# A change to a kernel

A Trainium2 kernel in Tile. Each change is traced through the code before it is run; then its result is given, and at the end why.

## The inputs

From the reference program:

~~~python
D_MODEL = 1024
BATCH = 1
SEQ = 256
DEPTH = 1
D_MIX = D_MODEL
RET_HEADS = 4
RET_DK = 128
RET_DV = 128
RET_CHUNK = 128
NSA_HEADS = 8
NSA_KV_GROUPS = 2
NSA_HPG = NSA_HEADS // NSA_KV_GROUPS
NSA_DH = 64
CMP_LEN = 32
CMP_STRIDE = 16
CMP_HID = 256
SEL_BLOCK = 64
SEL_TOPN = 16
WINDOW = 512
Q_BLOCK = 128
FORCED_SCORE = 1e9
ROPE_THETA = 10000.0
PEER_HEADS = 8
PEER_NKEYS = 128
PEER_EXPERTS = PEER_NKEYS * PEER_NKEYS
PEER_TOPK = 16
PEER_DQ = 256
PEER_DHALF = PEER_DQ // 2
PEER_TOK_BLOCK = 128
NORM_EPS = 1e-6
KV_COLS = NSA_KV_GROUPS * NSA_DH
IN_SPLITS = (RET_HEADS * RET_DK, RET_HEADS * RET_DK, RET_HEADS * RET_DV, RET_HEADS * RET_DV,
             NSA_HEADS * NSA_DH, KV_COLS, KV_COLS, KV_COLS, KV_COLS, KV_COLS, KV_COLS,
             NSA_HEADS * 3)
IN_COLS = sum(IN_SPLITS)
kernel_name = "hymba_retention_nsa_peer_block"
_drawn_inputs = setup_inputs
def setup_inputs(seed: int = 0) -> dict:
    key = jax.random.key(seed)
    ks = jax.random.split(key, 24)
    L = DEPTH
    def nrm(k, shape, s):
        return jax.random.normal(k, shape, jnp.float32) * s
    return {
        "x": nrm(ks[0], (BATCH, SEQ, D_MODEL), 1.0),
        "c": nrm(ks[1], (BATCH, D_MODEL), 1.0),
        "w_ada": nrm(ks[2], (L, D_MODEL, 6 * D_MODEL), 0.5 * D_MODEL ** -0.5),
        "b_ada": nrm(ks[3], (L, 6 * D_MODEL), 0.02),
        "g_norm_mix": 1.0 + nrm(ks[4], (L, D_MODEL), 0.02),
        "w_in": nrm(ks[5], (L, D_MODEL, IN_COLS), D_MODEL ** -0.5),
        "pe_cmp_k": nrm(ks[6], (L, CMP_LEN, NSA_DH), 0.1),
        "pe_cmp_v": nrm(ks[7], (L, CMP_LEN, NSA_DH), 0.1),
        "w_cmp_k1": nrm(ks[8], (L, CMP_LEN * NSA_DH, CMP_HID), (CMP_LEN * NSA_DH) ** -0.5),
        "b_cmp_k1": nrm(ks[9], (L, CMP_HID), 0.02),
        "w_cmp_k2": nrm(ks[10], (L, CMP_HID, NSA_DH), CMP_HID ** -0.5),
        "w_cmp_v1": nrm(ks[11], (L, CMP_LEN * NSA_DH, CMP_HID), (CMP_LEN * NSA_DH) ** -0.5),
        "b_cmp_v1": nrm(ks[12], (L, CMP_HID), 0.02),
        "w_cmp_v2": nrm(ks[13], (L, CMP_HID, NSA_DH), CMP_HID ** -0.5),
        "w_out": nrm(ks[14], (L, D_MIX, D_MODEL), D_MIX ** -0.5),
        "g_norm_ffn": 1.0 + nrm(ks[15], (L, D_MODEL), 0.02),
        "w_peer_q": nrm(ks[16], (L, D_MODEL, PEER_HEADS * PEER_DQ), D_MODEL ** -0.5),
        "peer_subkeys": nrm(ks[17], (L, PEER_HEADS, 2, PEER_NKEYS, PEER_DHALF), PEER_DHALF ** -0.5),
        "peer_down": nrm(ks[18], (L, PEER_EXPERTS, D_MODEL), D_MODEL ** -0.5),
        "peer_up": nrm(ks[19], (L, PEER_EXPERTS, D_MODEL), PEER_HEADS ** -0.5),
        "g_norm_final": 1.0 + nrm(ks[20], (D_MODEL,), 0.02),
    }
def setup_inputs(seed=0):
    import zlib
    import numpy as np
    out = dict(_drawn_inputs(seed))
    spreads = {}
    factors = {'b_ada': 3.115,
     'g_norm_mix': 7.646,
     'pe_cmp_k': 8.0,
     'pe_cmp_v': 7.506,
     'w_cmp_k1': 3.452,
     'b_cmp_k1': 8.0,
     'w_cmp_k2': 3.434,
     'b_cmp_v1': 40.92,
     'g_norm_ffn': 6.632,
     'g_norm_final': 8.257}
    for name, (base, spread) in spreads.items():
        noise = np.random.default_rng([zlib.crc32(name.encode()), seed]).standard_normal(out[name].shape)
        drawn = base * np.exp(spread * noise) if base else spread * noise
        out[name] = __import__('jax').numpy.asarray(drawn.astype(out[name].dtype))
    for name, factor in factors.items():
        out[name] = (out[name] * factor).astype(out[name].dtype)
    return out
~~~

## The kernel

This version passes the check below. Parts that the changes do not touch are left out, as marked.

~~~python
import math
from contextlib import ExitStack
import numpy as np
import concourse.bass as bass
import concourse.tile as tile
from concourse import mybir
from concourse.masks import make_identity
import concourse._compat as _compat
def _warn_once_fixed(msg, *args, **kwargs):
    pass
_compat.warn_once_per_call_stack = _warn_once_fixed
_compat.log.warn_once_per_call_stack = _warn_once_fixed
try:
    bass.log.warn_once_per_call_stack = _warn_once_fixed
except Exception:
    pass
F32 = mybir.dt.float32
F32R = mybir.dt.float32r
BF = mybir.dt.bfloat16
F16 = mybir.dt.float16
I32 = mybir.dt.int32
U32 = mybir.dt.uint32
AF = mybir.ActivationFunctionType
ALU = mybir.AluOpType
AX = mybir.AxisListType
PSUM = bass.MemoryType.PSUM
DRAM = bass.MemoryType.DRAM
P = 128
T = 256
D = 1024
KC = D // P
EPS = 1e-6
NEG = -1e30
TINY = float(np.finfo(np.float32).tiny)
NT = 128
WSC = 32768.0
RAW = 3
HB = 4
LB = 4
PRAW = 3
CQ = 1.7
CD = 1.15
GATE = 28
EARLY = 5
NF1 = 3
NF2 = 1
FAFTER = False
SPL = 1
CT = 1.1
AFTER = ("top",)
NCAND = 50
CAND = [(0, 0, 1, 16), (16, 1, 2, 8), (24, 2, 3, 5), (29, 3, 4, 4), (33, 4, 5, 3), (36, 5, 8, 2), (42, 8, 16, 1)]
def build(tc, I, out, dbg=None, stop=None):
    nc = tc.nc
    dbg = dbg or {}
    es = ExitStack()
    order = {"on": set()}
    class Ordered:
        def __init__(self, eng, name):
            self.eng, self.name = eng, name
        def __getattr__(self, name):
            fn = getattr(self.eng, name)
            def call(*a, **kw):
                i = fn(*a, **kw)
                if self.name in order["on"]:
                    tc.stamp_issue_order_token(i.ins, "start")
                return i
            return call
    V, S, G, PE = Ordered(nc.vector, "V"), Ordered(nc.scalar, "S"), nc.gpsimd, Ordered(nc.tensor, "PE")
    Q = Ordered(nc.sync, "Q")
    uid = [0]
    def mk(pool, shape, dt, tag, bufs=None):
        uid[0] += 1
        kw = {} if bufs is None else {"bufs": bufs}
        return pool.tile(list(shape), dt, tag=tag, name=f"{tag}_{uid[0]}", **kw)
    def dump(name, ap):
        if name in dbg:
            nc.gpsimd.dma_start(dbg[name], ap)
    def f(t):
        return t.bitcast(F32)
    pers = es.enter_context(tc.tile_pool(name="pers", bufs=1))
    stream = es.enter_context(tc.tile_pool(name="stream", bufs=3))
    psp = {}
    NB = {"S": 2, "T": 2, "C": 2, "O": 2, "acc": 4, "dn": 2, "w": 2}
    def psum_pool(name):
        if "es" in psp:
            psp["es"].close()
        psp["es"] = ExitStack()
        psp["p"] = psp["es"].enter_context(tc.tile_pool(name=name, bufs=1, space=PSUM, reuse_waits="tile"))
    psum_pool("ps1")
    dpool = es.enter_context(tc.tile_pool(name="dpool", bufs=1, space=DRAM))
    def bank(tag):
        return mk(psp["p"], (P, 512), F32, tag, bufs=NB[tag])
    ident = mk(pers, (P, P), F32, "ident")
    make_identity(nc, ident)
    x2d = mk(dpool, (P, 2, D), F32, "x2d")
    ga2d = mk(dpool, (1, D), F32, "ga2d")
    csd = mk(dpool, (1, D), F32, "csd")
    raws, splits, last = {}, {}, {}
    def load(key, src, shape=(P, D)):
        tag, bufs = {"A": ("rawA", 2), "B": ("rawB", 2), "wk": ("praw", PRAW), "wv": ("praw", PRAW)}.get(key[0], ("raw", RAW))
        r = mk(stream, (P, D), F32, tag, bufs=bufs)
        n = int(np.prod(shape[1:]))
        v = r[:, :n]
        if len(shape) == 3:
            v = v.rearrange("p (a b) -> p a b", a=shape[1])
        last["load"] = Q.dma_start(v, src)
        raws[key] = (r, n)
    def split(key, n=None):
        r, n = raws.pop(key)
        h = mk(stream, (P, D), F32R, "H", bufs=HB)
        l = mk(stream, (P, D), F32R, "L", bufs=LB)
        S.activation(h[:, :n], r[:, :n], AF.Copy)
        last["L"] = V.tensor_tensor(l[:, :n], r[:, :n], f(h[:, :n]), op=ALU.subtract)
        splits[key] = (h, l)
    def mm(o, a, b, start, stop):
        PE.matmul(o, a, b, start=start, stop=stop)
    def mm3(o, aH, aL, bH, bL, start, stop):
        PE.matmul(o, aH, bH, start=start, stop=False)
        PE.matmul(o, aH, bL, start=False, stop=False)
        PE.matmul(o, aL, bH, start=False, stop=stop)
    def rstd_of(pool, ss, n, inv, tag):
        v = mk(pool, (P, n), F32, tag + "v")
        V.tensor_scalar(v, ss, inv, EPS, op0=ALU.mult, op1=ALU.add)
# ... lines 125 to 129 left out
        V.tensor_tensor(t, y, y, op=ALU.mult)
        V.tensor_tensor(t, t, v, op=ALU.mult)
        V.tensor_scalar(t, t, -0.5, 1.5, op0=ALU.mult, op1=ALU.add)
        V.tensor_tensor(y, y, t, op=ALU.mult)
        return y
    def rstd_pair(pool, sa, sb, tag, between=lambda: None):
        u = mk(pool, (P, 1), F32, tag + "v")
        if sb is None:
            V.tensor_scalar(u, sa, D * EPS, None, op0=ALU.add)
        else:
            V.scalar_tensor_tensor(u, sa, sb, epsd, op0=ALU.add, op1=ALU.add)
        s = mk(pool, (P, 1), F32, tag + "s")
        S.activation(s, u, AF.Sqrt, scale=1.0 / D)
# ... lines 143 to 146 left out
        V.scalar_tensor_tensor(t, y, u, y, op0=ALU.mult, op1=ALU.mult)
# ... lines 148 to 150 left out
    pp = pre.enter_context(tc.tile_pool(name="pp", bufs=1))
    early = ExitStack()
    pe_ = early.enter_context(tc.tile_pool(name="pe", bufs=1))
    wk = early.enter_context(tc.tile_pool(name="wk", bufs=2))
# ... lines 155 to 158 left out
    def table(func, dep=None):
        t = mk(pers, (P, 1), F32, "tinyo", bufs=2)
        S.activation(t, tiny if dep is None else dep, func, scale=0.0)
    order["on"] = {"V", "S", "PE", "Q"}
    table(AF.Tanh)
# ... lines 164 to 169 left out
    for tt in range(2):
        Q.dma_start(xn[:, tt, :], I["x"][tt * P:(tt + 1) * P, :])
    adar = {}
    def load_ada(j):
        r = mk(pp, (P, D), F32, "adaraw", bufs=4)
        Q.dma_start(r, I["wadaT"][j])
        adar[j] = r
    load_ada(KC)
    load_ada(0)
    def row_bcast(dst, src, c0, tag="S", copy=lambda o, i: S.activation(o, i, AF.Copy)):
        for hf in range(2):
            b = bank(tag)
            for q in range(4):
                j = c0 + hf * 4 + q
                mm(b[:, q * P:(q + 1) * P], src[:, j:j + 1].to_broadcast([P, P]), ident, True, True)
            copy(dst[:, hf * 512:(hf + 1) * 512], b)
    cs = mk(pp, (P, D), F32, "cs")
    th = mk(pp, (P, KC), F32, "th")
    S.activation(th, ccol, AF.Tanh, scale=0.5)
    V.scalar_tensor_tensor(th, th, 1.0, ccol, op0=ALU.add, op1=ALU.mult)
# ... lines 190 to 192 left out
    late_copy = []
    row_bcast(cs, th, 0, "O", lambda o, i: late_copy.append((o, i)))
    V.tensor_copy(*late_copy[0])
    acc = mk(pers, (P, 48), F32, "acc")
    mod = mk(pers, (P, 48), F32, "mod")
    mcol = mk(pp, (P, 2, KC), F32, "mcol")
    def ada(j):
        if j not in adar:
            load_ada(j)
        w = adar.pop(j)
        V.scalar_tensor_tensor(w, w, 0.5, cs, op0=ALU.mult, op1=ALU.mult, accum_out=acc[:, j:j + 1])
    def ada_mod(a, b):
        V.tensor_tensor(mod[:, a:b], acc[:, a:b], badaT[:, a:b], op=ALU.add)
    def ada_m(n, a, b):
        s0 = (1 if n == 0 else 4) * KC
        V.scalar_tensor_tensor(mcol[:, n, a:b], mod[:, s0 + a:s0 + b], 1.0, gcols[:, n, a:b], op0=ALU.add, op1=ALU.mult)
    rest = [2 * KC + k for k in range(KC)] + [4 * KC + k for k in range(KC)] + [3 * KC + k for k in range(KC)]
    def filler(n=1):
        for _ in range(n):
            if rest:
                with (tc.issue_after(last["L"].ins) if FAFTER else ExitStack()):
                    ada(rest.pop(0))
    ss = mk(pp, (P, 2), F32, "ss")
    xT = mk(pe_, (P, KC, T), F32, "xT")
    for tt in range(2):
        xq = mk(stream, (P, D), F32, "praw", bufs=PRAW)
# ... lines 219 to 228 left out
    V.tensor_tensor(t1, r1, r1, op=ALU.mult)
    V.scalar_tensor_tensor(t1, t1, -0.5, v1, op0=ALU.mult, op1=ALU.mult)
    V.scalar_tensor_tensor(r1, t1, 1.5, r1, op0=ALU.add, op1=ALU.mult)
    dg1 = []
    for tt in range(2):
        dg = mk(pe_, (P, P), F32, f"dg1{tt}")
        V.tensor_scalar(dg, ident, r1[:, tt:tt + 1], None, op0=ALU.mult)
        dg1.append(dg)
    table(AF.Tanh, s1[:, 0:1])
    def x_product(i):
        b = bank("OC"[i // 2]).rearrange("p (a b) -> p a b", a=2)
        for kk in range(2):
            k = 2 * i + kk
            for tt in range(2):
                mm(b[:, kk, tt * P:(tt + 1) * P], xn[:, tt, k * P:(k + 1) * P], dg1[tt], True, True)
        return b
    def x_copy(i, b):
        S.activation(xT[:, 2 * i:2 * i + 2, :], b, AF.Copy)
# ... lines 247 to 252 left out
    NCB = 792
    def load_k(k):
        for j in (KC + k, k):
            if j not in adar:
                load_ada(j)
        load(("A", k), I["win_A"][k])
        load(("B", k), I["win_B"][k], (P, NCB))
    def m_col(k):
        V.tensor_scalar(mcol[:, 0, k:k + 1], acc[:, KC + k:KC + k + 1], gcols[:, 0, k:k + 1], gb[:, k:k + 1],
                        op0=ALU.mult, op1=ALU.add)
    highs = {}
    def a_high(k):
        r, _ = raws.pop(("A", k))
        h = mk(stream, (P, D), F32R, "H", bufs=HB)
        S.activation(h, r, AF.Copy)
        highs[k] = (r, h)
# ... lines 269 to 300 left out
        V.tensor_tensor(aL, ra, f(aH), op=ALU.subtract)
# ... lines 302 to 331 left out
    G.affine_select(negv, negv, pattern=[[0, 4], [-1, P]], compare_op=ALU.is_ge, fill=NEG, base=0,
                    channel_multiplier=1)
    G.tensor_copy(negm, negv)
    def rope(dst, src, tab, tt, nh, dh, v=0):
        ro = mk(wk, (P, 2, 512), F32, "sq", bufs=2)
        t1, t2 = ro[:, 0, :], ro[:, 1, :]
# ... lines 338 to 352 left out
    def c_split(c, i):
        if ("C", c, i) not in raws:
            load(("C", c, i), I["win_C"][c, i])
        split(("C", c, i))
# ... lines 357 to 371 left out
    def rope_r(src, tt):
        rn = mk(wk, (P, 512), F32, "rn", bufs=3)
        rope(rn, src, ropeR, tt, 4, 128)
        return rn
    def rope_rT(dst, rn, tt):
        b = bank("T")
        for q in range(4):
            PE.transpose(b[:, q * P:(q + 1) * P], rn[:, q * P:(q + 1) * P], ident)
        S.activation(dst[:, :, tt * P:(tt + 1) * P], b.rearrange("p (a b) -> p a b", a=4), AF.Copy)
    def kn_rope(tt):
        rope(kn[:, tt, :], pk[tt][:, :384], ropeN, tt, 6, 64)
        S.activation(vcn[:, tt, :], pk[tt][:, 384:], AF.Copy)
# ... lines 384 to 387 left out
    for tt in range(2):
# ... lines 389 to 434 left out
    for tt in range(2):
# ... lines 436 to 446 left out
    for tt in range(2):
# ... lines 448 to 453 left out
    def compress(kv):
        pe_t, b1_t, w2_t = cmpc[kv]
        b = bank("O")
        for tt in range(2):
# ... lines 458 to 463 left out
        for s in range(2):
            rows = slice(s * 64, (s + 1) * 64)
            bv = b[rows, :].rearrange("p (g t) -> p g t", g=2)
            for g in range(2):
                src = bv[:, g, s:s + 1]
                src = bass.AP(tensor=src.tensor, offset=src.offset, ap=[list(src.ap[0]), [2, 16], [16, 15]])
                V.tensor_tensor(blk[rows, :, g, :], src, pe_t[rows, :, None].to_broadcast([64, 16, 15]), op=ALU.add)
        b = bank("O")
        for i in range(4):
            key = ("w" + kv, i)
            load(key, I["w" + kv + "1"][:, i * 4:i * 4 + 4, :], (P, 4, 256))
            r, _ = raws.pop(key)
            for q in range(4):
                mm(b[:30, :256], blk[:, i * 4 + q].rearrange("p a b -> p (a b)"), r[:, q * 256:(q + 1) * 256],
# ... lines 478 to 488 left out
        V.tensor_tensor(w, u, u, op=ALU.mult)
        V.tensor_scalar(w, w, 0.044715, 1.0, op0=ALU.mult, op1=ALU.add)
        V.tensor_tensor(w, w, u, op=ALU.mult)
        S.activation(w, w, AF.Tanh, scale=math.sqrt(2.0 / math.pi))
        V.tensor_scalar(w, w, 1.0, 0.5, op0=ALU.add, op1=ALU.mult)
        V.tensor_tensor(hid, w, u, op=ALU.mult)
        b = bank("O")
        if kv == "k":
# ... lines 497 to 499 left out
            for g in range(2):
                rows = slice(g * 64, (g + 1) * 64)
                S.activation(kcT[rows, g, :15], b[rows, :15], AF.Copy)
        else:
            vc = mk(wk, (16, P), F32, "vc", bufs=1)
            for g in range(2):
# ... lines 506 to 513 left out
    compress("v")
    dump("kcT", kcT)
    dump("vblk", vblk)
    mixNH = mk(pp, (P, 4, T), F32R, "mixNH")
    mixNL = mk(pp, (P, 4, T), F32R, "mixNL")
    mixRH = mk(pp, (P, 4, T), F32R, "mixRH")
    mixRL = mk(pp, (P, 4, T), F32R, "mixRL")
    def cmp_softmax(tt):
# ... lines 522 to 526 left out
        V.tensor_tensor(s, b[:, :P].rearrange("p (h c) -> p h c", h=8),
                        cmask[:, tt, 0:1, :].to_broadcast([P, 8, 16]), op=ALU.add)
        m = mk(wk, (P, 8), F32, "cs_m")
        V.tensor_reduce(m, s, axis=AX.X, op=ALU.max)
        V.tensor_tensor(s, s, m[:, :, None].to_broadcast([P, 8, 16]), op=ALU.subtract)
        S.activation(s, s, AF.Exp)
        V.tensor_tensor(s, s, cmask[:, tt, 1:2, :].to_broadcast([P, 8, 16]), op=ALU.mult)
        V.tensor_reduce(m, s, axis=AX.X, op=ALU.add)
        V.tensor_scalar(m, m, TINY, None, op0=ALU.max)
        V.reciprocal(m, m)
        V.tensor_tensor(m, m, gate[:, tt, :, 0], op=ALU.mult)
        pc = mk(wk, (P, 8, 32), F32, "cs_p", bufs=1)
        G.memset(pc, 0.0)
        V.tensor_tensor(pc[:, :, :16], s, m[:, :, None].to_broadcast([P, 8, 16]), op=ALU.mult)
        b = bank("T")
        for g in range(2):
# ... lines 543 to 546 left out
    def attn_unit(tt, p):
        res = []
        heads = (0, 1)
        mx = mk(wk, (P, 4), F32, "a_mx", bufs=3)
        sm = mk(wk, (P, 4), F32, "a_sm", bufs=3)
# ... lines 552 to 554 left out
        if tt == 0:
# ... lines 556 to 558 left out
            mm(b, identb, negm.rearrange("p a b -> p (a b)"), False, True)
            V.tensor_reduce(mx, b.rearrange("p (a b) -> p a b", a=4), axis=AX.X, op=ALU.max, negate=True)
            bs = [b, b]
        else:
            for g in heads:
                b = bank("S")
                o = b.rearrange("p (a b) -> p a b", a=2)
                mm(b, qT[:, p, tq], keys[:, g].rearrange("p a b -> p (a b)"), True, False)
                mm(o[:, :, P:], identb, negm[:, :2, :], False, True)
                V.tensor_reduce(mx[:, g * 2:(g + 1) * 2], o, axis=AX.X, op=ALU.max, negate=True)
                bs.append(b)
        w = P * (tt + 1)
        for g in heads:
            pr = mk(wk, (P, 2, T), F32, "a_pr", bufs=7)
            for br in range(2):
                src = bs[g][:, g * 256 + br * P:g * 256 + br * P + P] if tt == 0 else bs[g][:, br * T:(br + 1) * T]
                S.activation(pr[:, br, :w], src, AF.Exp, bias=mx[:, g * 2 + br:g * 2 + br + 1],
                             accum_out=sm[:, g * 2 + br:g * 2 + br + 1])
            prs.append(pr)
        V.reciprocal(sm, sm)
        V.tensor_tensor(sm.rearrange("p (g b) -> p g b", g=2), sm.rearrange("p (g b) -> p g b", g=2),
                        gate[:, tt, p::4, 1:3], op=ALU.mult)
        for g in heads:
            for br in range(2):
                S.activation(prs[g][:, br, :w], prs[g][:, br, :w], AF.Copy,
# ... lines 584 to 591 left out
            S.activation(pT[:, :n, :], b[:, :n * P].rearrange("p (a b) -> p a b", a=n), AF.Copy)
            res.append(pT)
        return res
    def attn_pv(tt, p, res, pcT, ob):
        n = 2 * (tt + 1)
        for i in range(n + 1):
            for g in range(2):
                o = ob[g * 64:(g + 1) * 64, p * P:(p + 1) * P]
                if i < n:
                    br, m = i // (tt + 1), i % (tt + 1)
                    mm(o, vs[:, m, br * P + g * 64:br * P + (g + 1) * 64], res[g][:, i, :], i == 0, False)
                else:
                    mm(o, vblk[:, p, g * 64:(g + 1) * 64], pcT[:, g, :], False, True)
    def to_mix(mH, mL, tt, b):
        bv = b.rearrange("p (a b) -> p a b", a=4)
        tq = slice(tt * P, (tt + 1) * P)
        a = S.activation(mH[:, :, tq], bv, AF.Copy)
        b = V.tensor_tensor(mL[:, :, tq], bv, f(mH[:, :, tq]), op=ALU.subtract)
        return a, b
    def nsa(tt):
        pcT = cmp_softmax(tt)
        ob = bank("O")
        for p in range(4):
            res = attn_unit(tt, p)
            attn_pv(tt, p, res, pcT, ob)
        to_mix(mixNH, mixNL, tt, ob)
    decay = mk(pe_, (P, 4, T), F32, "xT")
    Q.dma_start(decay, I["decay"])
    sT = mk(pe_, (P, 4, T), F32, "sT")
    sT1 = mk(pe_, (P, 4, P), F32, "sT1")
    for hd in range(4):
        b = bank("S")
        mm(b[:, :T], krT[:, hd, :P], qrT[:, hd, :], True, True)
        mm(b[:, T:T + P], krT[:, hd, P:], qrT[:, hd, P:], True, True)
        V.tensor_tensor(sT[:, hd, :], b[:, :T], decay[:, hd, :], op=ALU.mult)
        V.tensor_tensor(sT1[:, hd, :], b[:, T:T + P], decay[:, hd, :P], op=ALU.mult)
    nsa(0)
    nsa(1)
    rv = mk(pe_, (P, 2, 512), F32, "rv")
    prv = half(1, lambda i: None, NF1)
    for tt in range(2):
        S.activation(rv[:, tt, :], prv[tt], AF.Copy)
    yns = []
    for tt in range(2):
        mv = mk(wk, (P, 4, 2), F32, "mv")
        b = bank("O")
        for hd in range(4):
            o = b[:, hd * P:(hd + 1) * P]
            vh = slice(hd * P, (hd + 1) * P)
            if tt == 0:
                mm(o, sT[:, hd, :P], rv[:, 0, vh], True, True)
            else:
                mm(o, sT[:, hd, P:T], rv[:, 0, vh], True, False)
                mm(o, sT1[:, hd, :], rv[:, 1, vh], False, True)
        for hd in range(4):
# ... lines 647 to 653 left out
        for hd in range(4):
            vh = slice(hd * P, (hd + 1) * P)
            V.tensor_scalar(yn[:, vh], b[:, vh], mv[:, hd, 0:1], ry[:, hd:hd + 1], op0=ALU.subtract, op1=ALU.mult)
        yns.append(yn)
    prg = half(2, lambda i: None, NF2)
    for tt in range(2):
        sg = mk(wk, (P, 512), F32, "sg", bufs=2)
        yn = yns[tt]
        S.activation(sg, prg[tt], AF.Tanh, scale=0.5)
        V.scalar_tensor_tensor(sg, sg, 1.0, prg[tt], op0=ALU.add, op1=ALU.mult)
        V.scalar_tensor_tensor(yn, yn, 0.5, sg, op0=ALU.mult, op1=ALU.mult)
        dump(f"ret{tt}", yn)
        b = bank("T")
        for q in range(4):
# ... lines 668 to 671 left out
    wop = pre.enter_context(tc.tile_pool(name="wo", bufs=1, reuse_waits="tile"))
    wos = []
    for k in range(KC):
        load(("wout", k), I["wout"][k])
        r, _ = raws.pop(("wout", k))
        h = mk(wop, (P, D), F32R, f"woH{k}")
        l = mk(wop, (P, D), F32R, f"woL{k}")
        S.activation(h, r, AF.Copy)
        V.tensor_tensor(l, r, f(h), op=ALU.subtract)
        wos.append((h, l))
        filler()
    filler(99)
# ... lines 684 to 693 left out
    for tt in range(2):
        tq = slice(tt * P, (tt + 1) * P)
        xm = [mk(wop, (P, 512), F32, "xm", bufs=3) for _ in range(2)]
        cuts = (0, 512, 1024) if tt == 0 else (0, 512, 768, 1024)
        for j, (c0, c1) in enumerate(zip(cuts, cuts[1:])):
            hs = slice(c0, c1)
            b = bank("CCO"[j])[:, :c1 - c0]
            for i, k in enumerate((4, 5, 6, 7, 0, 1, 2, 3)):
                mH, mL = (mixRH, mixRL) if k < 4 else (mixNH, mixNL)
                h, l = wos[k]
                for n, (a, w) in enumerate(((mH, h), (mH, l), (mL, h))):
# ... lines 705 to 714 left out
        V.tensor_scalar(dg, ident, y, t, op0=ALU.mult, op1=ALU.mult)
        bs = [bank("T"), bank("T")]
        if tt:
            for hf in range(2):
                s4 = mod[:, 3 * KC + hf * 4:3 * KC + hf * 4 + 4]
                mm(bs[hf].rearrange("p (a b) -> p a b", a=4), ident, s4[:, :, None].to_broadcast([P, 4, P]), True, False)
        for hf, b in enumerate(bs):
            ks = slice(hf * 4, hf * 4 + 4)
            for q in range(4):
                mm(b[:, q * P:(q + 1) * P], xm[hf][:, q * P:(q + 1) * P], dg, not tt, not tt or q == 3)
            bv = b.rearrange("p (a b) -> p a b", a=4)
            if tt:
# ... lines 727 to 729 left out
            for q in range(4):
                k = hf * 4 + q
                S.activation(h2H[:, k, tq], bv[:, q, :], AF.Identity, bias=shift[k])
                V.scalar_tensor_tensor(h2L[:, k, tq], bv[:, q, :], shift[k], f(h2H[:, k, tq]), op0=ALU.add,
                                       op1=ALU.subtract)
    dump("x2", xn)
    dump("h2T", f(h2H))
    spill = nc.gpsimd.dma_start(x2d, xn)
    behind.close()
    for i in range(3):
        load(("wq", i), I["wq"][i])
    pre.close()
    if stop == "prefix":
        Q.dma_start(out[0:P, :], f(h2H).rearrange("p a b -> p (a b)")[:, :D])
        psp["es"].close()
        es.close()
        return
    psum_pool("ps3")
    gt = es.enter_context(tc.tile_pool(name="gt", bufs=2, reuse_waits="tile"))
    vlo = es.enter_context(tc.tile_pool(name="vlo", bufs=1, reuse_waits="tile"))
    vls = mk(vlo, (P, (NT // 2 + 4) * T), F32, "VL")
    VL = vls[:, :NT // 2 * T].rearrange("p (a b) -> p a b", a=NT // 2)
    small = vls[:, NT // 2 * T:]
    late = ExitStack()
    tabs = late.enter_context(tc.tile_pool(name="tabs", bufs=1, side="right", reuse_waits="tile"))
    tks = ExitStack()
    tk = tks.enter_context(tc.tile_pool(name="tk", bufs=1, side="right", reuse_waits="tile"))
    WG = 4
    tab = small[:, :T].bitcast(F16).rearrange("p (a b) -> p a b", a=2)
    tabw = small[:, T:T + T // 2].bitcast(F16)
    tabl = small[:, 2 * T:3 * T]
    iow = small[:, 3 * T:4 * T].bitcast(F16).rearrange("p (a b) -> p a b", b=WG)
    subT = mk(tk, (P, 16, P), F32, "subT")
    ioi = mk(tk, (P, P, WG), I32, "ioi")
    with tc.issue_after(spill.ins):
        nc.gpsimd.dma_start(subT, I["subT"])
        G.iota(ioi, pattern=[[1, P], [0, WG]], base=0, channel_multiplier=0)
    V.tensor_copy(iow, ioi)
    ioj = mk(tk, (P, NCAND, 16), BF, "ioj")
    V.tensor_copy(ioj, ioi[:, :NCAND, 0:1].to_broadcast([P, NCAND, 16]))
    tv1 = [mk(tk, (P, 16, 16), F32, f"tv1_{t}") for t in range(2)]
    ti1 = [mk(tk, (P, 16, 16), U32, f"ti1_{t}") for t in range(2)]
    VH = []
    state = {"t0": 0, "na": 0}
    def vtile(n):
        return VL[:, n, :] if n < NT // 2 else VH[0][:, n - NT // 2, :]
    def q_unit(i):
        h, l = splits.pop(("wq", i))
        b = bank("acc")[:, :T]
        for k in range(KC):
            ks = slice(k * P, (k + 1) * P)
            mm3(b, h[:, ks], l[:, ks], h2H[:, k, :], h2L[:, k, :], k == 0, k == KC - 1)
        q = mk(tk, (P, T), F32, "qTi", bufs=2)
        S.activation(q, b, AF.Copy)
        return i, q
    def score_unit(i, q):
        b = bank("w")[:, :T].rearrange("p (a b) -> p a b", a=2)
        for tt in range(2):
            mm(b[:, tt, :], q[:, tt * P:(tt + 1) * P], subT[:, i, :], True, True)
        s = mk(tk, (P, 2, P), F32, "sco", bufs=8)
        S.activation(s, b, AF.Copy)
        return s
    def top16(src, vals, idx, n, tag):
        V.max(vals[:, 0:8], src)
        V.max_index(idx[:, 0:8], vals[:, 0:8], src)
        s2 = mk(tk, (P, n), F32, tag, bufs=2)
        V.match_replace(s2, vals[:, 0:8], src, -3.0e38)
        V.max(vals[:, 8:16], s2)
        V.max_index(idx[:, 8:16], vals[:, 8:16], s2)
    def top_gen(sc):
        for i in range(16):
            while i not in sc:
                yield None
            b = sc.pop(i)
            for tt in range(2):
                top16(b[:, tt, :], tv1[tt][:, i, :], ti1[tt][:, i, :], P, "s2")
                yield 1.1
        for tt in range(2):
            fi = mk(tk, (P, 8, 2, 16), F32, "fi", bufs=2)
            V.tensor_copy(fi, ti1[tt].rearrange("p (a b) c -> p a b c", b=2))
            V.tensor_scalar(fi[:, :, 0, :], fi[:, :, 0, :], 128.0, None, op0=ALU.mult)
            v4 = tv1[tt].rearrange("p (a b) c -> p a b c", b=2)
            cand = mk(tk, (P, 8, NCAND), F32, "cand", bufs=2)
            cidx = mk(tk, (P, 8, NCAND), F32, "cidx", bufs=2)
            for src, dst in ((v4, cand), (fi, cidx)):
                for o, a0, a1, nb in CAND:
                    n = (a1 - a0) * nb
                    V.tensor_tensor(dst[:, :, o:o + n].rearrange("p h (a b) -> p h a b", b=nb),
                                    src[:, :, 0, a0:a1, None].to_broadcast([P, 8, a1 - a0, nb]),
                                    src[:, :, 1, None, 0:nb].to_broadcast([P, 8, a1 - a0, nb]), op=ALU.add)
                yield 1.1
            tv = mk(tk, (P, 8, 16), F32, "tv", bufs=2)
            tp = mk(tk, (P, 8, 16), U32, "tp", bufs=2)
            tpf = mk(tk, (P, 8, 16), BF, "tpf", bufs=2)
            ev = mk(tk, (P, 8, 16), F32, "ev", bufs=2)
            pend = None
            for p in range(8):
                top16(cand[:, p, :], tv[:, p, :], tp[:, p, :], NCAND, "s3")
                V.tensor_copy(tpf[:, p, :], tp[:, p, :])
                oh = mk(tk, (P, NCAND, 16), BF, "oh", bufs=2)
                V.tensor_tensor(oh, ioj, tpf[:, p:p + 1, :].to_broadcast([P, NCAND, 16]), op=ALU.is_equal)
                oe = mk(tk, (P, NCAND, 16), F32, "oe", bufs=3)
                G.tensor_tensor(oe, oh, cidx[:, p, :, None].to_broadcast([P, NCAND, 16]), op=ALU.mult)
                if pend is not None:
                    V.tensor_reduce(ev[:, p - 1, :], pend.rearrange("p j k -> p k j"), axis=AX.X, op=ALU.add)
                pend = oe
                yield 2.1
            V.tensor_reduce(ev[:, 7, :], pend.rearrange("p j k -> p k j"), axis=AX.X, op=ALU.add)
            ex = mk(tk, (P, 8, 16), F32, "ex", bufs=2)
            V.tensor_tensor(ex, tv, tv[:, :, 0:1].to_broadcast([P, 8, 16]), op=ALU.subtract)
            S.activation(ex, ex, AF.Exp)
            sm = mk(tk, (P, 8), F32, "smx", bufs=2)
            V.tensor_reduce(sm, ex, axis=AX.X, op=ALU.add)
            V.reciprocal(sm, sm)
            V.tensor_tensor(ex, ex, sm[:, :, None].to_broadcast([P, 8, 16]), op=ALU.mult)
            ei = mk(tk, (P, P), I32, "ei", bufs=2)
            V.tensor_copy(ei, ev.rearrange("p a b -> p (a b)"))
            e1 = mk(tk, (P, 2, P), I32, "e1", bufs=2)
            V.tensor_scalar(e1[:, 0, :], ei, 7, None, op0=ALU.arith_shift_right)
            V.tensor_scalar(e1[:, 1, :], ei, 127, None, op0=ALU.bitwise_and)
            ef = mk(tk, (P, 2, P), F32, "ef", bufs=2)
            V.tensor_copy(ef, e1)
            yield 1.3
            b = bank("w")[:, :3 * P].rearrange("p (a b) -> p a b", a=3)
            PE.transpose(b[:, 0, :], ef[:, 0, :], ident)
            PE.transpose(b[:, 1, :], ef[:, 1, :], ident)
            PE.transpose(b[:, 2, :], ex.rearrange("p a b -> p (a b)"), ident)
            tq = slice(tt * P, (tt + 1) * P)
            S.activation(tab[:, :, tq], b[:, 0:2, :], AF.Copy)
            wt = mk(tk, (P, P), F32, "wt", bufs=2)
            S.activation(wt, b[:, 2, :], AF.Copy, scale=WSC)
            dump(f"e{tt}", ev)
            dump(f"w{tt}", ex)
            V.tensor_copy(tabw[:, tq], wt)
            V.tensor_tensor(tabl[:, tq], wt, tabw[:, tq], op=ALU.subtract)
            yield 1.0
    def w_gen(ohp):
        half = NT // 2
        for gi in range(T // 4):
            t0 = gi * 4
            oh = []
            for n in (1, 0):
                o = mk(ohp, (P, P, WG), F16, f"o{n}")
                V.tensor_tensor(o, iow, tab[:, n, None, t0:t0 + WG].to_broadcast([P, P, WG]), op=ALU.is_equal)
                oh.append(o)
            ow = [mk(ohp, (P, P, WG), F16, f"ow{n}") for n in range(2)]
            V.tensor_tensor(ow[0], oh[1], tabw[:, None, t0:t0 + WG].to_broadcast([P, P, WG]), op=ALU.mult)
            for t in range(WG):
                S.activation(ow[1][:, :, t], oh[1][:, :, t], AF.Copy, scale=tabl[:, t0 + t:t0 + t + 1])
            b = bank("w").rearrange("p (a b) -> p a b", a=4)
            for t in range(WG):
                for n in range(2):
                    mm(b[:, t, :], oh[0][:, :, t], ow[n][:, :, t], n == 0, n == 1)
            yield 1.0
            bv = b.rearrange("p t i -> p i t")
            na = state["na"]
            for i0, buf in ((0, VL), (half, VH[0])):
                a = min(max(na - i0, 0), half)
                o = buf[:, :, t0:t0 + 4]
                if a:
                    V.scalar_tensor_tensor(o[:, :a, :], bv[:, i0:i0 + a, :], 1.0 / WSC, o[:, :a, :], op0=ALU.mult,
                                           op1=ALU.mult)
                if a < half:
                    S.activation(o[:, a:, :], bv[:, i0 + a:i0 + half, :], AF.Copy, scale=1.0 / WSC)
            state["t0"] = t0 + 4
            yield 0.4
    def down_unit(n):
        h, l = splits.pop(("down", n))
        b = bank("dn" if phase == "up" or n % 3 == 2 else "acc")[:, :T]
        for k in range(KC):
            ks = slice(k * P, (k + 1) * P)
# ... lines 901 to 910 left out
    acc_o = []
    tl = VL.rearrange("p a b -> p (a b)")
    def gate_unit(m):
        cs2 = tl[:, 0:D]
        sm = tl[:, 5 * D:6 * D]
        id2, cols2, ga, row = sm[:, :P], sm[:, P:P + 72], sm[:, 2 * P:2 * P + KC], sm[:KC, 3 * P:4 * P]
        if m == 0:
            Q.dma_start(cs2, csd.to_broadcast([P, D]))
            Q.dma_start(cols2, I["cols"])
            make_identity(nc, id2)
        elif m <= KC:
            j = 5 * KC + m - 1
            w = tl[:, (1 + m % 4) * D:(2 + m % 4) * D]
            Q.dma_start(w, I["wadaT"][j])
            V.scalar_tensor_tensor(w, w, 0.5, cs2, op0=ALU.mult, op1=ALU.mult, accum_out=ga[:, m - 1:m])
        elif m == KC + 1:
            V.tensor_tensor(ga, ga, cols2[:, 5 * KC:6 * KC], op=ALU.add)
            b = bank("w")
            PE.transpose(b[:KC, :P], ga, id2)
            S.activation(row, b[:KC, :P], AF.Copy)
            Q.dma_start(ga2d.rearrange("o (k p) -> (o k) p", k=KC), row)
    def up_units(js, ap):
        ops = []
        for j in js:
            h, l = splits.pop(("up", j))
            v = vtile(j)
            a1 = mk(ap, (P, T), F32R, "a1", bufs=3)
            a2 = mk(ap, (P, T), F32R, "a2", bufs=3)
            S.activation(a1, v, AF.Copy)
            V.tensor_tensor(a2, v, f(a1), op=ALU.subtract)
            ops.append((j, h, l, a1, a2))
        if len(js) > 1:
            table(AF.Sqrt, f(ops[-1][3])[:, 0:1])
        for tt in range(2):
            tq = slice(tt * P, (tt + 1) * P)
            for hf in range(2):
                parts = 2 if len(js) > 1 and tt and hf else 1
                w = 512 // parts
                for c0 in range(0, 512, w):
                    for j, h, l, a1, a2 in ops:
                        for n, (a, b) in enumerate(((a1, h), (a1, l), (a2, h))):
                            mm(acc_o[tt][hf][:, c0:c0 + w], a[:, tq], b[:, hf * 512 + c0:hf * 512 + c0 + w],
                               j == 0 and n == 0, j == NUP - 1 and n == 2 and c0 + w == 512)
    NDN = NT if not dbg.get("_nt") else dbg["_nt"]
    NUP = NDN
    units = [("wq", i) for i in range(16)]
    side = []
    issued_u = [3]
    splitted = [0]
    seq = list(units)
    dn = list(range(NDN))
    seq += [("down", n) for n in dn]
    upn = [0]
    PRE = 4
    def load_to(i):
        while issued_u[0] <= i and issued_u[0] < len(seq):
            u = seq[issued_u[0]]
            load(u, I[u[0]][u[1]])
            issued_u[0] += 1
    def split_to(i):
        while splitted[0] <= i and splitted[0] < len(seq):
            with ExitStack() as late_:
                if splitted[0] < EARLY:
                    for a in mixed:
                        late_.enter_context(tc.issue_after(a.ins))
                split(seq[splitted[0]])
            splitted[0] += 1
    gen = None
    sc = {}
    phase = "top"
    gen = top_gen(sc)
    ohs = ExitStack()
    i = 0
    credit = 0.0
    qs = []
    apool = None
    LAST = 3
    while i < len(seq):
        load_to(i + PRE)
        split_to(i + SPL)
        u, n = seq[i]
        if phase == "up" and i == len(seq) - LAST:
            split_to(len(seq) - 1)
            up_units([m for _, m in seq[i:]], apool)
            break
        ready, qs = qs, []
        if u == "wq":
            qs.append(q_unit(n))
        for j, q in ready:
            sc[j] = score_unit(j, q)
        if u == "down":
            down_unit(n)
        elif u == "up":
            up_units([n], apool)
            if n >= GATE and n % 4 == 0:
                gate_unit((n - GATE) // 4)
        i += 1
        credit = min(credit + (CQ if u == "wq" else CT if phase == "top" else CD), 3.0)
        while gen is not None and credit > 0:
            try:
                with (tc.issue_after(last["L"].ins) if phase in AFTER else ExitStack()):
                    c = next(gen)
            except StopIteration:
                c = 0
                if phase == "top":
                    tks.close()
                    vhi = es.enter_context(tc.tile_pool(name="vhi", bufs=1, reuse_waits="tile"))
                    VH.append(mk(vhi, (P, NT // 2, T), F32, "VH"))
                    ohp = ohs.enter_context(tc.tile_pool(name="ohp", bufs=2, side="right", reuse_waits="tile"))
                    gen = w_gen(ohp)
                    phase = "w"
                else:
                    gen = None
                    phase = "up"
                    ohs.close()
                    late.close()
                    apool = es.enter_context(tc.tile_pool(name="ap", bufs=2, side="right", reuse_waits="tile"))
                    acc_o += [[bank("acc"), bank("acc")], [bank("acc"), bank("acc")]]
                    rest = seq[issued_u[0]:]
                    head = seq[:issued_u[0]]
                    new = []
                    j = 0
                    for m, uu in enumerate(rest):
                        new += [("up", j), uu]
                        j += 1
                    new += [("up", m) for m in range(j, NUP)]
                    seq = head + new
                    dump("V", VL)
            if c is None:
                break
            credit -= c
# ... lines 1042 to 1044 left out
    nc.gpsimd.dma_start(x2s, x2d)
    nc.gpsimd.dma_start(g2s, ga2d.to_broadcast([P, D]))
    nc.gpsimd.dma_start(gfs, I["gfin"].to_broadcast([P, D]))
    order["on"] = {"V", "S", "PE", "Q"}
    ys = [tl[:, (4 + tt) * D:(5 + tt) * D] for tt in range(2)]
    jk = tl[:, 6 * D:7 * D]
    ss3 = [mk(apool, (P, 3), F32, f"ss3{tt}") for tt in range(2)]
    def gated(tt, c0, c1):
        return acc_o[tt][c0 // 512][:, c0 % 512:c0 % 512 + c1 - c0], ys[tt][:, c0:c1], x2s[:, tt, c0:c1], g2s[:, c0:c1]
    def y_mult(*p):
        b, y, x2, g2 = gated(*p)
        V.tensor_tensor(y, b, g2, op=ALU.mult)
    def y_add(*p):
        b, y, x2, g2 = gated(*p)
        V.tensor_tensor(y, y, x2, op=ALU.add)
    def y_sq(i, tt, c0, c1):
        S.activation(jk[:, c0:c1], ys[tt][:, c0:c1], AF.Square, accum_out=ss3[tt][:, i:i + 1])
    def y_g(eng, tt, c0, c1):
        eng.tensor_tensor(ys[tt][:, c0:c1], ys[tt][:, c0:c1], gfs[:, c0:c1], op=ALU.mult)
    def put(hf, tt):
        (nc.scalar if hf and tt else nc.sync).dma_start(out[tt * P:(tt + 1) * P, hf * 512:(hf + 1) * 512],
                                           ys[tt][:, hf * 512:(hf + 1) * 512])
    lo, hi, h0, h1 = (0, 512), (512, 1024), (512, 768), (768, 1024)
# ... lines 1068 to 1072 left out
    y_mult(1, *lo)
    r0 = rstd_pair(apool, ss3[0][:, 0:1], ss3[0][:, 1:2], "r30", lambda: y_add(1, *lo))
    V.tensor_tensor(r0[0], r0[0], r0[1], op=ALU.mult)
    y_sq(0, 1, *lo)
# ... lines 1077 to 1088 left out
    V.tensor_tensor(ss3[1][:, 0:1], ss3[1][:, 0:1], ss3[1][:, 1:2], op=ALU.add)
    r1 = rstd_pair(apool, ss3[1][:, 0:1], ss3[1][:, 2:3], "r31", lambda: y_g(V, 1, *h1))
    for hf, c in enumerate((lo, hi)):
        y = ys[1][:, c[0]:c[1]]
# ... lines 1093 to 1096 left out
_NAMES = ["x", "wadaT", "cols", "win_A", "win_B", "win_C", "wout", "pekT", "wk1", "bk1T",
          "wk2", "pevT", "wv1", "bv1T", "wv2", "wq", "subT", "down", "up", "gfin", "ropeN", "ropeR", "decay", "cmask",
          "rep", "bmask"]
def kernel(**inputs):
# ... lines 1101 to 1105 left out
    for n in _NAMES:
        a = host[n]
        arrays[f"in_{n}_dram"] = a
        aps[n] = nc.dram_tensor(f"in_{n}_dram", a.shape, mybir.dt.from_np(a.dtype), kind="ExternalInput").ap()
    o = nc.dram_tensor("out_0_dram", (T, D), F32, kind="ExternalOutput").ap()
# ... lines 1111 to 1114 left out
def host_arrays(i):
# ... lines 1116 to 1122 left out
    rq, rk, rv, rg, nq, kc, vc, ks, vs, kw, vw, gt = np.split(
        w, np.cumsum([512, 512, 512, 512, 512, 128, 128, 128, 128, 128, 128]), axis=1)
    perm = [0, 4, 1, 5, 2, 6, 3, 7]
    nq = nq.reshape(D, 8, 64)[:, perm].reshape(D, 512)
# ... lines 1127 to 1142 left out
    def rope_table(d):
        inv = np.float32(10000.0) ** (-np.arange(0, d, 2, dtype=np.float32) / np.float32(d))
        a = pos[:, None] * inv[None, :]
        c, s = np.cos(a), np.sin(a)
        t = np.stack([np.concatenate([c, c], 1), np.concatenate([-s, s], 1)], 1)
        return t.reshape(2, P, 2, d).transpose(1, 0, 2, 3).astype(np.float32)
# ... lines 1149 to 1169 left out
~~~

## The check

Each version is built for the chip and then run in the instruction-level simulator with its race detector on. The run must end, and the outputs must be finite and agree with the reference within bounds. A version can fail by a data race, a semaphore race, a deadlock, NaN or inf, wrong values, a read of memory that it has not written, or a refusal by the build. The simulator fills memory that was never written with NaN and refuses most reads of bytes that still belong to an earlier tile. Tile gives a tile its slot at its first write; tiles of one tag take their slots in the order in which the code first writes them, while other ready work may be reordered; a deadlock over slots is found when the kernel is built.

## Change 1, to the kernel above

~~~diff
--- before.py
+++ after.py
@@ -46,6 +46,7 @@
 NF2 = 1
 FAFTER = False
 SPL = 1
+ZC = 2048
 CT = 1.1
 AFTER = ("top",)
 NCAND = 50
@@ -96,6 +97,8 @@
     x2d = mk(dpool, (P, 2, D), F32, "x2d")
     ga2d = mk(dpool, (1, D), F32, "ga2d")
     csd = mk(dpool, (1, D), F32, "csd")
+    wd2 = mk(dpool, (NT * P, P), F32, "wd")
+    wd = wd2.rearrange("a (b o) -> (a b) o", o=1)
     raws, splits, last = {}, {}, {}
     def load(key, src, shape=(P, D)):
         tag, bufs = {"A": ("rawA", 2), "B": ("rawB", 2), "wk": ("praw", PRAW), "wv": ("praw", PRAW)}.get(key[0], ("raw", RAW))
@@ -625,6 +628,11 @@
         mm(b[:, T:T + P], krT[:, hd, P:], qrT[:, hd, P:], True, True)
         V.tensor_tensor(sT[:, hd, :], b[:, :T], decay[:, hd, :], op=ALU.mult)
         V.tensor_tensor(sT1[:, hd, :], b[:, T:T + P], decay[:, hd, :P], op=ALU.mult)
+    zero = mk(pe_, (P, ZC), F32, "zero")
+    G.memset(zero, 0.0)
+    wz = wd2.rearrange("(p a) b -> p (a b)", p=P)
+    for i in range(NT * P // ZC):
+        G.dma_start(wz[:, i * ZC:(i + 1) * ZC], zero)
     nsa(0)
     nsa(1)
     rv = mk(pe_, (P, 2, 512), F32, "rv")
@@ -747,7 +755,7 @@
     psum_pool("ps3")
     gt = es.enter_context(tc.tile_pool(name="gt", bufs=2, reuse_waits="tile"))
     vlo = es.enter_context(tc.tile_pool(name="vlo", bufs=1, reuse_waits="tile"))
-    vls = mk(vlo, (P, (NT // 2 + 4) * T), F32, "VL")
+    vls = mk(vlo, (P, NT // 2 * T + 576), F32, "VL")
     VL = vls[:, :NT // 2 * T].rearrange("p (a b) -> p a b", a=NT // 2)
     small = vls[:, NT // 2 * T:]
     late = ExitStack()
@@ -755,16 +763,22 @@
     tks = ExitStack()
     tk = tks.enter_context(tc.tile_pool(name="tk", bufs=1, side="right", reuse_waits="tile"))
     WG = 4
-    tab = small[:, :T].bitcast(F16).rearrange("p (a b) -> p a b", a=2)
-    tabw = small[:, T:T + T // 2].bitcast(F16)
-    tabl = small[:, 2 * T:3 * T]
-    iow = small[:, 3 * T:4 * T].bitcast(F16).rearrange("p (a b) -> p a b", b=WG)
+    tab = small[:, :P].bitcast(F16).rearrange("p (a b) -> p a b", a=2)
+    tabw = small[:, P:P + P // 2].bitcast(F16)
+    tabl = small[:, 192:320]
+    iow = small[:, 320:576].bitcast(F16).rearrange("p (a b) -> p a b", b=WG)
     subT = mk(tk, (P, 16, P), F32, "subT")
     ioi = mk(tk, (P, P, WG), I32, "ioi")
+    tok = mk(tk, (P, 1), I32, "tok")
+    tokf = mk(tk, (P, 1), F32, "tokf")
     with tc.issue_after(spill.ins):
         nc.gpsimd.dma_start(subT, I["subT"])
         G.iota(ioi, pattern=[[1, P], [0, WG]], base=0, channel_multiplier=0)
+        G.iota(tok, pattern=[[P, 1]], base=0, channel_multiplier=1)
     V.tensor_copy(iow, ioi)
+    V.tensor_copy(tokf, tok)
+    exd = mk(tabs, (P, 8, 16), F32, "exd")
+    eid = mk(tabs, (P, 8, 16), I32, "eid")
     ioj = mk(tk, (P, NCAND, 16), BF, "ioj")
     V.tensor_copy(ioj, ioi[:, :NCAND, 0:1].to_broadcast([P, NCAND, 16]))
     tv1 = [mk(tk, (P, 16, 16), F32, f"tv1_{t}") for t in range(2)]
@@ -804,7 +818,7 @@
             for tt in range(2):
                 top16(b[:, tt, :], tv1[tt][:, i, :], ti1[tt][:, i, :], P, "s2")
                 yield 1.1
-        for tt in range(2):
+        for tt in (1, 0):
             fi = mk(tk, (P, 8, 2, 16), F32, "fi", bufs=2)
             V.tensor_copy(fi, ti1[tt].rearrange("p (a b) c -> p a b c", b=2))
             V.tensor_scalar(fi[:, :, 0, :], fi[:, :, 0, :], 128.0, None, op0=ALU.mult)
@@ -822,32 +836,36 @@
             tp = mk(tk, (P, 8, 16), U32, "tp", bufs=2)
             tpf = mk(tk, (P, 8, 16), BF, "tpf", bufs=2)
             ev = mk(tk, (P, 8, 16), F32, "ev", bufs=2)
-            pend = None
             for p in range(8):
                 top16(cand[:, p, :], tv[:, p, :], tp[:, p, :], NCAND, "s3")
                 V.tensor_copy(tpf[:, p, :], tp[:, p, :])
-                oh = mk(tk, (P, NCAND, 16), BF, "oh", bufs=2)
-                V.tensor_tensor(oh, ioj, tpf[:, p:p + 1, :].to_broadcast([P, NCAND, 16]), op=ALU.is_equal)
-                oe = mk(tk, (P, NCAND, 16), F32, "oe", bufs=3)
-                G.tensor_tensor(oe, oh, cidx[:, p, :, None].to_broadcast([P, NCAND, 16]), op=ALU.mult)
-                if pend is not None:
-                    V.tensor_reduce(ev[:, p - 1, :], pend.rearrange("p j k -> p k j"), axis=AX.X, op=ALU.add)
-                pend = oe
-                yield 2.1
-            V.tensor_reduce(ev[:, 7, :], pend.rearrange("p j k -> p k j"), axis=AX.X, op=ALU.add)
-            ex = mk(tk, (P, 8, 16), F32, "ex", bufs=2)
+                yield 0.8
+            ex = exd if tt else mk(tk, (P, 8, 16), F32, "ex", bufs=1)
             V.tensor_tensor(ex, tv, tv[:, :, 0:1].to_broadcast([P, 8, 16]), op=ALU.subtract)
             S.activation(ex, ex, AF.Exp)
             sm = mk(tk, (P, 8), F32, "smx", bufs=2)
             V.tensor_reduce(sm, ex, axis=AX.X, op=ALU.add)
             V.reciprocal(sm, sm)
             V.tensor_tensor(ex, ex, sm[:, :, None].to_broadcast([P, 8, 16]), op=ALU.mult)
-            ei = mk(tk, (P, P), I32, "ei", bufs=2)
+            for p in range(8):
+                oh = mk(tk, (P, NCAND, 16), BF, "oh", bufs=2)
+                V.tensor_tensor(oh, ioj, tpf[:, p:p + 1, :].to_broadcast([P, NCAND, 16]), op=ALU.is_equal)
+                oe = mk(tk, (P, NCAND, 16), F32, "oe", bufs=2)
+                V.tensor_tensor(oe, oh, cidx[:, p, :, None].to_broadcast([P, NCAND, 16]), op=ALU.mult)
+                V.tensor_reduce(ev[:, p, :], oe.rearrange("p j k -> p k j"), axis=AX.X, op=ALU.add)
+                if tt:
+                    V.tensor_scalar(ev[:, p, :], ev[:, p, :], float(P), tokf, op0=ALU.mult, op1=ALU.add)
+                    V.tensor_copy(eid[:, p, :], ev[:, p, :])
+                    put_weights(p)
+                yield 1.8
+            if tt:
+                continue
+            ei = mk(tk, (P, P), I32, "ei", bufs=1)
             V.tensor_copy(ei, ev.rearrange("p a b -> p (a b)"))
-            e1 = mk(tk, (P, 2, P), I32, "e1", bufs=2)
+            e1 = mk(tk, (P, 2, P), I32, "e1", bufs=1)
             V.tensor_scalar(e1[:, 0, :], ei, 7, None, op0=ALU.arith_shift_right)
             V.tensor_scalar(e1[:, 1, :], ei, 127, None, op0=ALU.bitwise_and)
-            ef = mk(tk, (P, 2, P), F32, "ef", bufs=2)
+            ef = mk(tk, (P, 2, P), F32, "ef", bufs=1)
             V.tensor_copy(ef, e1)
             yield 1.3
             b = bank("w")[:, :3 * P].rearrange("p (a b) -> p a b", a=3)
@@ -856,16 +874,27 @@
             PE.transpose(b[:, 2, :], ex.rearrange("p a b -> p (a b)"), ident)
             tq = slice(tt * P, (tt + 1) * P)
             S.activation(tab[:, :, tq], b[:, 0:2, :], AF.Copy)
-            wt = mk(tk, (P, P), F32, "wt", bufs=2)
+            wt = mk(tk, (P, P), F32, "wt", bufs=1)
             S.activation(wt, b[:, 2, :], AF.Copy, scale=WSC)
-            dump(f"e{tt}", ev)
-            dump(f"w{tt}", ex)
             V.tensor_copy(tabw[:, tq], wt)
             V.tensor_tensor(tabl[:, tq], wt, tabw[:, tq], op=ALU.subtract)
             yield 1.0
+    sync = mybir.DependencyInfo(mybir.DependencyClass.Sync, mybir.DependencyReason.DATA)
+    placed = []
+    def put_weights(p):
+        group = []
+        for k in range(16):
+            i = G.indirect_dma_start(wd, bass.IndirectOffsetOnAxis(ap=eid[:, p, k:k + 1], axis=0),
+                                     exd[:, p, k:k + 1], None, compute_op=ALU.add)
+            for o in group:
+                tc.declare_no_dep(i.ins, o.ins, reason="a head's places all differ")
+            for o in placed:
+                tc.add_manual_dep(i.ins, o.ins.name, sync, reason="the head before has been added")
+            group.append(i)
+        placed[:] = group
     def w_gen(ohp):
         half = NT // 2
-        for gi in range(T // 4):
+        for gi in range(P // 4):
             t0 = gi * 4
             oh = []
             for n in (1, 0):
@@ -934,6 +963,7 @@
         for j in js:
             h, l = splits.pop(("up", j))
             v = vtile(j)
+            V.tensor_tensor(v[:, P:], v[:, P:], wts.pop(j), op=ALU.mult)
             a1 = mk(ap, (P, T), F32R, "a1", bufs=3)
             a2 = mk(ap, (P, T), F32R, "a2", bufs=3)
             S.activation(a1, v, AF.Copy)
@@ -966,6 +996,12 @@
         while issued_u[0] <= i and issued_u[0] < len(seq):
             u = seq[issued_u[0]]
             load(u, I[u[0]][u[1]])
+            if u[0] == "up":
+                w = mk(apool, (P, P), F32, "wt2", bufs=2)
+                i_ = Q.dma_start(w, wd2[u[1] * P:(u[1] + 1) * P, :])
+                for o in placed:
+                    tc.add_manual_dep(i_.ins, o.ins.name, sync, reason="all heads have been added")
+                wts[u[1]] = w
             issued_u[0] += 1
     def split_to(i):
         while splitted[0] <= i and splitted[0] < len(seq):
@@ -975,6 +1011,7 @@
                         late_.enter_context(tc.issue_after(a.ins))
                 split(seq[splitted[0]])
             splitted[0] += 1
+    wts = {}
     gen = None
     sc = {}
     phase = "top"
~~~

### Trace

1. Hunks in order.
- `ZC = 2048`: new constant.
- `wd2`: DRAM tile (16384, 128) F32; `wd` views it as (2097152, 1).
- `zero` (128, 2048) F32 in `pe_`, GpSimd memset, eight SWDGE DMAs into `wd2`.
- `vls` shrinks from 17408 to 16960 columns.
- `tab`, `tabw`, `tabl`, `iow` repacked into 576 columns; `tok`, `tokf` in `tk`; `exd`, `eid` in `tabs`.
- Second `top_gen` loop runs `tt` as (1, 0).
- One-hot index extraction moves after the softmax, onto VectorE; `tt = 1` calls `put_weights` and skips the tables; several tags drop to `bufs=1`.
- `put_weights`: 16 accumulating indirect DMAs per head, manual dependencies.
- `w_gen` runs 32 groups instead of 64.
- `up_units` multiplies `v[:, P:]` by `wts.pop(j)`.
- `load_to` loads tag `wt2` (`bufs=2`, `apool`) on `Q` for each "up" unit; `wts` dict.

2. Zeroing. `wz` is (128, 16384); 16384 / 2048 = 8 DMAs, first columns 0:2048, last 14336:16384, so all of `wd2` is written. `wd` and `wz` are views of one pool tile, whose write-after-write edges Tile tracks, so the scatters follow the zeroing. `zero` adds 8192 bytes per partition in the early phase; the other tiles of `pe_`, `pp` and `wk` are partly left out, so that total cannot be formed.

3. Repacking. `small[:, :128]` as F16 gives 256 elements, `tab` (128, 2, 128). `tabw` is 128:192, 128 F16. `tabl` is 192:320, 128 F32. `iow` is 320:576, 512 F16 = 128 × 4. The ranges are disjoint and end at 576. Only `tt = 0` reaches the table writes, with `tq` = 0:128; `w_gen` reads `t0` = 0 to 124, plus 4. `gate_unit` and the tail use `tl` up to 7168 of 16384 columns, unaffected.

4. Scatter index. `tok` with `pattern=[[P, 1]]`, `channel_multiplier=1` holds the partition number. The index is expert × 128 + token; the largest is 16383 × 128 + 127 = 2097151, the last row of `wd`, exact in fp32 below 2^24. `exd` is written by the softmax before the head loop; `eid[:, p, :]` is written directly before `put_weights(p)`. The Trainium skill, "DMA: Bandwidth & Descriptors", states that accumulation during DMA needs the GpSimd queue, that scatter indices must be unique within one DMA, and that an accumulating DMA must wait for any other access of the same bytes. The queue is GpSimd. Within one DMA the token term differs per partition. Within a head the 16 candidates are distinct pairs, so the addresses differ. Across heads, `tc.add_manual_dep(i.ins, o.ins.name, sync, ...)` makes each DMA wait for all 16 of the previous head, and head 7 closes the chain for the `wt2` loads.

5. Does the race detector treat the 16 DMAs with `declare_no_dep` as overlapping accesses of the whole `wd`? The bytes are disjoint by step 4. How the detector sizes an indirect access, the Trainium skill does not say; this stays a possible fault only.

6. Pool lifetimes. `exd` and `eid` live in `tabs`, closed by `late.close()` with `reuse_waits="tile"`, so `apool` tiles that reuse the bytes wait for the scatters. `tokf` in `tk` is read only inside `top_gen`. `put_weights` is defined before `top_gen` first runs.

7. Who writes `v[:, P:]`? `w_gen` now writes columns 0:128 of `VL` and `VH` only. Columns 128:256 must come from `down_unit`, whose deciding lines (901 to 910) are left out and which the diff does not alter. The printed `w_gen` shows the division of labour: for tiles below `na` it multiplies into existing activations, for later tiles it stores weights. What `down_unit` does with columns at or past `state["t0"]`, now ending at 128, is not visible; the verdict does not rest on it. Expert orientation agrees: tile `j` rows are experts j × 128 + row in both `wd2[j*P:(j+1)*P, :]` and the matmul path (`arith_shift_right` 7 picks the tile, `bitwise_and` 127 the partition).

8. Slots of `wt2`. With `PRE = 4`, `load_to(i + 4)` runs before unit `i` is processed. After the switch the sequence is head, then up0, down a, up1, down a+1, and so on. Let up0 sit at position h. At `i = h − 4` the loads are raw(up0), wt2(0). At `h − 3`, raw(down a). At `h − 2`, raw(up1), wt2(1): both slots are taken. At `h − 1`, raw(down a+1). At `h`, raw(up2), then wt2(2), which needs slot 0, freed by the multiply in `up_units([0])`, written later in the same trip. What does that multiply need? `vtile(0)` and wt2(0), both produced earlier. On VectorE it stands behind `split(h + 1)`, whose raw load precedes wt2(2) on `Q`. This trip closes.

9. The pure "up" part. `order["on"]` may hold `Q` and `V` in issue order (lines changing it may be left out), so the strict case is taken. At trip `i`, `Q` has issued raw(i+4), wt2(i+4); wt2(i+4) needs the slot of wt2(i+2), freed by multiply i+2. VectorE order: L(i+1), mult(i), L(i+2), mult(i+1), L(i+3), mult(i+2). So mult(i+2) needs raw(i+3) and wt2(i+2), both ahead of wt2(i+4) on `Q`. raw(i+3) with `RAW = 3` needs split(i), earlier on both engines. raw(i+5), behind wt2(i+4), is first needed by L(i+5), after mult(i+2). L(i+3) with `LB = 4` needs the matmuls of unit i−1, which depend on earlier work only. No cycle forms.

10. Last trip, `LAST = 3`: units 125, 126, 127. All loads are issued, `Q` ending raw(126), wt2(126), raw(127), wt2(127). `split_to(i + SPL)` and then `split_to(len(seq) - 1)` give L(126), L(127). wt2(126) needs the slot of wt2(124), freed by mult(124) in the previous trip, behind L(125); raw(127) follows, needing split(124). wt2(127) needs mult(125), which stands behind L(127), whose raw(127) precedes wt2(127) on `Q`. H and L hold 125 to 127 plus 124, four slots; `a1`, `a2` hold three. Three weights pass through two slots in turn, since each multiply frees its slot at once.

11. `gate_unit` DMAs on `Q`: at n = 28 they write `tl` ranges of tiles already consumed (m = 0 covers tiles 0 to 3 and 20 to 23), and wait only on earlier reads. They sit behind wt2(n+4) in the queue. In the pure part that load needs mult(n+2). For `1 <= m <= KC`, the `scalar_tensor_tensor` of `gate_unit` in trip n needs its `Q.dma_start(w, ...)`, issued behind wt2(n+4), while mult(n+2) stands behind that VectorE instruction in written order. With both engines held in written order this is a cycle, which step 9 did not cover. In the alternating part, while the four positions ahead alternate too, the lookahead reaches only up(n+2), whose slot is freed by mult(n), ahead of the gate instruction, so no cycle forms there.

12. Which case holds? Gate trips are n = 28 to 60 in steps of 4, and 64. Credits: the top phase costs 35.2 + 23 + 25.3, about 84; the wq trips give about 24, leaving about 54 down trips at 1.1. `w_gen` costs 32 × 1.4 = 44.8, 39 trips at 1.15. About 93 downs are done, about 97 issued, so about 31 pairs alternate: n = 32 falls at or past the border, in the pure part. Whether the cycle binds depends on written order being held: the later `order["on"] = {"V", "S", "PE", "Q"}` before the tail would be redundant unless an omitted line switches ordering off earlier, and without it Tile may reorder ready work, placing the gate load ahead of the waiting `wt2` load.

13. Weighing. No printed line gives a certain fault. The possible ones rank: slot cycle of step 11, space for `zero`, detector treatment of step 5, contents of `v[:, P:]`. The riskiest new access is the `wt2` load from `wd2`, closed by the "all heads have been added" dependency. The forecast is a pass, with a deadlock the likeliest alternative.

Verdict before the run: it passes the check (chance of passing: 57 in 100).

### Result

The version passed the check. It also gave the right result on a Trainium2 chip.

## Why change 1 passed

A near version failed with a data race:

~~~text
RaceCondition: Single-core race (core 0)
READ(wd_5_74) without proper synchronization with prior op WRITE(wd_5_74) that updates DMASW1_49 to 192, but this READ only waited on DMASW1_49 >= 176. Both are SDMA packets (numbered per (queue, engine) ring, over the whole run, in the order their producers registered them): prior is packet #89 on SWDGE queue 0 (qPoolDynamic) engine 0; current is packet #93 on SWDGE queue 0 (qPoolDynamic) engine 0: same ring (engine 0), but no packet from #89 up to (not including) #93 carries DMB, and a bit on the later packet itself orders nothing before it. Remedy: DMB on the earlier packet (or one between  [cut]
[cut]
~~~

From that version to this one:

~~~diff
--- before.py
+++ after.py
@@ -887,10 +887,8 @@
             i = G.indirect_dma_start(wd, bass.IndirectOffsetOnAxis(ap=eid[:, p, k:k + 1], axis=0),
                                      exd[:, p, k:k + 1], None, compute_op=ALU.add)
-            tc.stamp_issue_order_token(i.ins, "places")
             for o in group:
                 tc.declare_no_dep(i.ins, o.ins, reason="a head's places all differ")
-            if not group:
-                for o in placed:
-                    tc.add_manual_dep(i.ins, o.ins.name, sync, reason="the head before has been added")
+            for o in placed:
+                tc.add_manual_dep(i.ins, o.ins.name, sync, reason="the head before has been added")
             group.append(i)
         placed[:] = group
~~~

The weakest place is `put_weights`. An accumulating DMA reads and then writes `wd`, and two heads may pick the same expert for one token, so the same address. The Trainium skill, "DMA: Bandwidth & Descriptors", gives the rule: an accumulating DMA must wait for the completion semaphore of an earlier access of those bytes, and a shared engine or queue does not put the earlier write before the later read.

The keeping line is `for o in placed: tc.add_manual_dep(i.ins, o.ins.name, sync, ...)`, run for every `k`: each of a head's 16 DMAs waits for all 16 of the head before. Within a head, `declare_no_dep` rests on distinct experts.

The near version put that edge under `if not group:`, so only a head's first DMA had it; the other 15 leaned on `tc.stamp_issue_order_token(i.ins, "places")`. The message fits: READ(wd_5_74) waited on DMASW1_49 >= 176, while the prior WRITE raises it to 192, one DMA's 16 short, both on one ring with no barrier between. The pair is likely a scatter of one head and a non-first scatter of the next; the message does not name them, and why the first DMA's wait did not cover it is not printed. The message's remedy, as far as it is printed, is a DMB bit; the skill page says such bits are set inside the descriptor generators and leaves authors the semaphore. The near version on a chip: not run.

The trace in hindsight. Step 4 decided it: each DMA waits "for all 16 of the previous head". Step 13 ranked the `wt2` load riskiest; the near run points to the scatter chain instead.

False: step 11, "m = 0 covers tiles 0 to 3 and 20 to 23"; `id2` and `cols2` span columns 5120 to 5320 of `tl`, tile 20 only.

Also false: step 12's "about 24". Sixteen wq trips at `CQ = 1.7`, less 0.4 lost at the cap of 3.0, give about 27, so about 52 down trips remain in the top phase, about 91 downs are done at the switch and 33 pairs alternate. Trip n = 32 is then the last alternating one; its lookahead still reaches up(35), so the doubt of step 11 stands.

Step 7 rested on left-out `down_unit` lines; step 12 guessed that ordering is switched off earlier.

The result settles four doubts: `zero` fits, the detector accepts the `declare_no_dep` group, `v[:, P:]` holds right values, and step 11's slot cycle does not bind.

To carry over. When accumulating DMAs are grouped with `declare_no_dep` and chained by hand, check that every DMA of a group, not only the first, has a completion dependency on every DMA of the earlier group that may touch the same bytes. Sharing a DMA queue does not stand in for that wait.
